# A change to a kernel

A Trainium2 kernel in raw Bass. Each change is traced through the code before it is run; then its result is given, and at the end why.

## The inputs

From the reference program:

~~~python
D_MODEL = 1024
BATCH = 1
SEQ = 256
DEPTH = 2
MLA_HEADS = 8
MLA_NOPE = 64
MLA_ROPE = 32
MLA_V = 64
MLA_QK = MLA_NOPE + MLA_ROPE
MLA_Q_RANK = 256
MLA_KV_RANK = 128
ROPE_THETA = 10000.0
Q_BLOCK = 128
MOBA_HEADS = 8
MOBA_HEAD_DIM = 64
MOBA_W = MOBA_HEADS * MOBA_HEAD_DIM
MOBA_BLOCK = 256
MOBA_TOPK = 3
MOBA_Q_CHUNK = 16
S5_GROUP = 16
S5_GROUPS = D_MODEL // S5_GROUP
S5_STATE = 64
S5_CHUNK = 128
DT_MIN = 1e-3
DT_MAX = 1e-1
D_FF = 4 * D_MODEL
EPS = 1e-6
N_EVEN = (DEPTH + 1) // 2
N_ODD = DEPTH // 2
IN_SIZES = [MLA_Q_RANK, MLA_KV_RANK, MLA_ROPE, MOBA_W, MOBA_W, MOBA_W]
IN_COLS = sum(IN_SIZES)
IN_SPLITS = [int(v) for v in np.cumsum(IN_SIZES)[:-1]]
MIX_WIDTH = MLA_HEADS * MLA_V + MOBA_W
DEPTH_2 = 1
D_MIX = D_MODEL
CONV_CH = D_MIX // 2
CONV_GROUPS = 8
CONV_K = 3
N_HEADS = 8
N_KV_HEADS = 2
HEAD_DIM = 64
ATTN_WIDTH = N_HEADS * HEAD_DIM
KV_WIDTH = N_KV_HEADS * HEAD_DIM
IN_WIDTH = 3 * CONV_CH + ATTN_WIDTH + 2 * KV_WIDTH
WINDOW = 128
BLOCK = 128
def setup_inputs(seed=0):
    out = dict(first_inputs(seed))
    for name, value in second_inputs(seed + 1).items():
        if name != "x":
            out[name + "_2"] = value
    return out
def setup_inputs(seed=0):
    import zlib
    import numpy as np
    out = dict(_drawn_inputs(seed))
    spreads = {}
    factors = {'mix_norm_g': 5.642,
     'g_cq': 8.0,
     'g_ckv': 8.0,
     'g_qn_mla': 8.0,
     'g_kn_mla': 8.0,
     'g_qn_moba': 8.0,
     'g_kn_moba': 8.0,
     'lam_re': 64.0,
     'lam_im': 30.368,
     'log_dt': 34.544,
     'b_re': 40.392,
     'b_im': 41.152,
     'c_re': 42.0,
     'c_im': 40.736,
     'b_ada_2': 3.953,
     'norm1_g_2': 2.674,
     'q_norm_g_2': 8.0,
     'k_norm_g_2': 8.0,
     'sinks_2': 200.0,
     'rel_bias_2': 11.591,
     'conv_out_g_2': 102.439,
     'attn_out_g_2': 100.492,
     'norm2_g_2': 30.16,
     'ffn_norm_g': 4.872,
     'peer_wq_2': 3.788,
     'peer_keys_2': 3.868,
     'peer_u_2': 4.853,
     'peer_v_2': 3.876}
    for name, (base, spread) in spreads.items():
        noise = np.random.default_rng([zlib.crc32(name.encode()), seed]).standard_normal(out[name].shape)
        drawn = base * np.exp(spread * noise) if base else spread * noise
        out[name] = jnp.asarray(drawn.astype(out[name].dtype))
    for name, factor in factors.items():
        out[name] = (out[name] * factor).astype(out[name].dtype)
    return out
~~~

## The kernel

This version passes the check below. Parts that the changes do not touch are left out, as marked.

~~~python
import math
from contextlib import ExitStack
import concourse.bass as bass
from concourse import mybir
import numpy as np
ALU = mybir.AluOpType
ACT = mybir.ActivationFunctionType
AX = mybir.AxisListType
F32 = mybir.dt.float32
F32R = mybir.dt.float32r
U32 = mybir.dt.uint32
I32 = mybir.dt.int32
NEG = -1.0e30
EPS = 1e-6
UNIT = 1024
NRAW = 4
CUT = 512
NHL = 4
# ... lines 19 to 21 left out
OFF_RING = 32768
OFF_XR = OFF_RING + NRAW * UNIT
OFF_GB = OFF_XR + 2048
OFF_HN = OFF_GB + 2048
OFF_SM = OFF_HN + 2048
# ... lines 27 to 38 left out
SML, SMN = small_layout()
OFF_ST = OFF_SM + SMN
NST = 420
WORDS = OFF_ST + NST
class Line:
    def __init__(self, eng, sem):
        self.eng, self.sem, self.n, self.todo, self.seen = eng, sem, 0, [], {}
        self.prev = None
    def wait(self, *after):
        for tok in after:
# ... lines 49 to 53 left out
            sem, val = tok
            if self.seen.get(id(sem), 0) < val:
                self.seen[id(sem)] = val
                self.todo.append(lambda s=sem, v=val: self.eng.wait_ge(s, v))
    def __call__(self, fn, *after, inc=True):
        self.wait(*after)
        if inc:
            self.n += 1
            self.todo.append(lambda: fn(self.eng).then_inc(self.sem, 1))
            self.prev = (self.sem, self.n)
            return self.prev
        self.todo.append(lambda: fn(self.eng))
        return None
    def dma(self, fn, sem, *after):
        self.wait(*after)
        self.todo.append(lambda: fn(self.eng).then_inc(sem, 16))
# ... lines 70 to 76 stand in the diff
        hth = ctx.enter_context(nc.sbuf_tensor("act_hi", [128, 2048], F32R))
        htl = ctx.enter_context(nc.sbuf_tensor("act_lo", [128, 2048], F32R))
        wh = ctx.enter_context(nc.sbuf_tensor("w_hi", [128, NHL * CUT], F32R))
        wl = ctx.enter_context(nc.sbuf_tensor("w_lo", [128, NHL * CUT], F32R))
        ps = [ctx.enter_context(nc.psum_tensor(f"ps{i}", [128, 512], F32)) for i in range(8)]
        sem = lambda n: ctx.enter_context(nc.semaphore(n))
        P = Line(nc.tensor, sem("pe_done"))
        D = Line(nc.vector, sem("dve_done"))
        A = Line(nc.scalar, sem("act_done"))
        G = Line(nc.gpsimd, sem("pool_done"))
        ring_sem = [sem(f"ring{i}") for i in range(NRAW)]
# ... lines 88 to 93 stand in the diff
            for d in dims:
                n *= d
            ap = ar[p0:p1, off:off + n]
            if len(dims) == 2:
                ap = ap.rearrange("p (a b) -> p a b", a=dims[0])
            elif len(dims) == 3:
                ap = ap.rearrange("p (a b c) -> p a b c", a=dims[0], b=dims[1])
            return ap
        def sm(name, p1=128):
            o, n = SML[name]
            return ar[0:p1, OFF_SM + o:OFF_SM + o + n]
        def B(ap, shape):
            return ap.to_broadcast(list(shape))
        def bank(i, *dims, off=0):
            n = 1
            for d in dims:
                n *= d
            ap = ps[i][:, off:off + n]
            if len(dims) == 2:
                ap = ap.rearrange("p (a b) -> p a b", a=dims[0])
            elif len(dims) == 3:
                ap = ap.rearrange("p (a b c) -> p a b c", a=dims[0], b=dims[1])
            return ap
        fr = [[] for _ in range(8)]
        st_at = [0]
        def stat(n):
            assert st_at[0] + n <= NST - 32
            o = OFF_ST + st_at[0]
            st_at[0] += n
            return o
# ... lines 124 to 131 stand in the diff
            ff += [("w_ff2", T["w_ff2"][layer, u], UNIT, 2) for u in range(32)]
# ... lines 133 to 141 stand in the diff
        plan += [("peer_u", T["peer_u"][u], UNIT, 2) for u in range(128)]
        plan += [("peer_v", T["peer_v"][u], UNIT, 2) for u in range(128)]
        raw_free = {}
        cuts = [(i, c) for i, x in enumerate(plan) for c in range(x[3])]
        hl_ready, hl_free = {}, {}
        at = dict(plan=0, made=0, taken=0)
        def raw(i):
            o = OFF_RING + (i % NRAW) * UNIT
            return ar[:, o:o + plan[i][2]], (ring_sem[i % NRAW], 16 * (i // NRAW + 1))
        def cut_weights(n):
            i, c = cuts[n]
            src, landed = raw(i)
            w = plan[i][2] // plan[i][3]
            src = src[:, c * w:(c + 1) * w]
            o = (n % NHL) * CUT
            free = hl_free.get(n - NHL)
            hi, lo = wh[:, o:o + w], wl[:, o:o + w]
# ... lines 159 to 162 left out
        def take(name):
            n = at["taken"]
            at["taken"] += 1
            i, c = cuts[n]
            assert plan[i][0] == name and i == at["plan"], (name, plan[i][0])
            if c == plan[i][3] - 1:
                at["plan"] += 1
            while at["made"] <= min(n + AHEAD, len(cuts) - 1):
                cut_weights(at["made"])
                at["made"] += 1
            o = (n % NHL) * CUT
            w = plan[i][2] // plan[i][3]
            return wh[:, o:o + w], wl[:, o:o + w], hl_ready[n], n
        def take_raw(name):
# ... lines 177 to 179 left out
            src, landed = raw(i)
            return src, landed, i
        def mms(lst, after=()):
            tok = None
            for k, (o, l, r, s, e) in enumerate(lst):
                tok = P(lambda eng, o=o, l=l, r=r, s=s, e=e: eng.matmul(o, l, r, start=s, stop=e),
                        *(after if k == 0 else ()), inc=(k == len(lst) - 1))
            return tok
        def p3(o, l, r, s, e):
            return [(o, l[0], r[0], s, False), (o, l[0], r[1], False, False), (o, l[1], r[0], False, e)]
        def tps(lst, after=()):
            tok = None
            for k, (o, i, idn) in enumerate(lst):
                tok = P(lambda eng, o=o, i=i, idn=idn: eng.transpose(o, i, idn),
                        *(after if k == 0 else ()), inc=(k == len(lst) - 1))
            return tok
        ident = sm("ident")
        xr = V(OFF_XR, 2, 1024)
        HH = hth[:, :].rearrange("p (a b) -> p a b", a=8)
        HL = htl[:, :].rearrange("p (a b) -> p a b", a=8)
        HQ = [(hth[:, 512 * q:512 * (q + 1)], htl[:, 512 * q:512 * (q + 1)]) for q in range(4)]
        def cut_act(hi, lo, src, *after):
            A(act(hi, src, ACT.Copy), *after)
            D(tt(lo, src, hi.bitcast(F32), ALU.subtract), A.prev, *after)
            return [A.prev, D.prev]
        hn = V(OFF_HN, 2, 1024)
        def tt(o, a, b, op):
            return lambda e: e.tensor_tensor(o, a, b, op)
        def ts(o, a, s1, s2, op0, op1=None):
            if op1 is None:
                return lambda e: e.tensor_scalar(o, a, s1, None, op0)
            return lambda e: e.tensor_scalar(o, a, s1, s2, op0, op1)
        def stt(o, a, s, b, op0, op1):
            return lambda e: e.scalar_tensor_tensor(out=o, in0=a, scalar=s, in1=b, op0=op0, op1=op1)
        def act(o, a, f, **k):
            return lambda e: e.activation(o, a, f, **k)
        def cp(o, a):
            return lambda e: e.tensor_copy(o, a)
        def rstd(ss, n, dst, *after):
            D(ts(dst, ss, 1.0 / n, EPS, ALU.mult, ALU.add), *after)
            A(act(dst, dst, ACT.Sqrt), D.prev)
            return D(lambda e: e.reciprocal(dst, dst), A.prev)
        norm_tp = {}
        def norm_T(gain, ready, at_raw, shift=None, extra=None, cut=True):
            hT = V(at_raw, 8, 256)
            free = P.prev
            toks, his = [], []
            so = stat(2)
# ... lines 228 to 230 left out
            sq = A.prev
# ... lines 232 to 237 left out
            for n in range(4):
                t, b = n // 2, n % 2
                half = slice(512 * b, 512 * b + 512)
# ... lines 241 to 245 left out
            for n in range(4):
# ... lines 247 to 249 left out
                dst = hT[sl]
# ... lines 251 to 256 left out
                if cut:
                    A(act(HH[sl], dst, ACT.Copy), D.prev, free)
                    his.append(A.prev)
                    toks.append(A.prev)
                    if n > 0:
                        low(n - 1)
                else:
                    toks.append(D.prev)
            if cut:
# ... lines 266 to 283 stand in the diff
                lst = []
                for kk in range(4):
                    k = 4 * c + kk
# ... lines 287 to 363 stand in the diff
        kv_r = A.prev
# ... lines 365 to 394 stand in the diff
                m = min(4, nh - 4 * b)
                tk = tps([(ps[bk][0:d, k * 128:(k + 1) * 128], src[:, (4 * b + k) * d:(4 * b + k + 1) * d], ident)
                          for k in range(m)], [ready, fr[bk]])
# ... lines 398 to 429 stand in the diff
                bk = u % 2
                sv, sp = sbuf(u), bank(bk, 2, K)
                war = tok[u - 5]["t"] if u >= 5 else None
                if c["bias"] is not None:
                    D(tt(sv, sp, c["bias"], ALU.add), tok[u]["s"], war)
                elif K == 128:
                    D(tt(sv, sp, B(sm("cmask").unsqueeze(1), [128, 2, 128]), ALU.add), tok[u]["s"], war)
                else:
                    D(tt(sv[:, :, 128:256], sp[:, :, 128:256], B(sm("cmask").unsqueeze(1), [128, 2, 128]), ALU.add),
# ... lines 439 to 471 left out
            def copy(u):
                bk = 2 + u % 2
                war = tok[u - 3]["o"] if u >= 3 else None
# ... lines 475 to 478 left out
            def values(u):
# ... lines 480 to 483 left out
                tok[u]["o"] = mms([(ps[bk][64 * h:64 * h + 64, 0:128], c["v"][h][kb], pt[:, h * nk + kb, :],
                                    kb == 0, kb == nk - 1) for h in range(2) for kb in range(nk)],
                                  [tok[u]["pt"], fr[bk]])
            def out_copy(u):
                bk = 4 + u % 2
                A(act(units[u]["o"], ps[bk][:, 0:128], ACT.Copy), tok[u]["o"])
                fr[bk] = [A.prev]
            stages = [scores, mask, exps, norm, turn, copy, values, out_copy]
            for step in range(n + len(stages) - 1):
# ... lines 493 to 500 stand in the diff
            qt, kt, d = ((qt1, kt1, 96), (qt2, kt2, 64))[fam]
            for hp in range(4):
                for t in range(2):
                    K = 128 * (t + 1)
                    hs = (2 * hp, 2 * hp + 1)
                    if fam == 0:
                        vv = [[kv4[:, kb, h, 64:128] for kb in range(2)] for h in hs]
                    else:
                        vv = [[proj[:, kb, 1440 + 64 * h:1504 + 64 * h] for kb in range(2)] for h in hs]
# ... lines 510 to 516 stand in the diff
                    xs = xr[:, t, 512 * j:512 * (j + 1)]
                    if gate is None:
                        D(tt(xs, bank(bk, 512), xs, ALU.add), tk)
                    else:
                        tmp = V(OFF_HN + 512 * t, 512)
                        D(tt(tmp, bank(bk, 512), gate[:, 512 * j:512 * (j + 1)], ALU.mult), tk)
                        D(tt(xs, tmp, xs, ALU.add), D.prev)
                    fr[bk] = [D.prev]
                lin_tok(wname, 512, (HH, HL), ready, done, 2 * j)
            return [D.prev, D.prev]
        oT_r = []
# ... lines 528 to 533 stand in the diff
        ct2 = ar[:, CO + 8:CO + 16]
        MT = OFF_ST + NST - 32
        modT = V(MT, 4, 8)
        gb = V(OFF_GB, 2, 1024)
        def ada_setup():
            A(act(ct2, sm("c"), ACT.Exp, scale=-1.0), got_in)
            D(ts(ct2, ct2, 1.0, None, ALU.add), A.prev)
            D(lambda e: e.reciprocal(ct2, ct2), D.prev)
# ... lines 542 to 548 left out
        def ada_fetch(n, *after):
            if n < ada_at["stop"]:
                A.dma(lambda e, n=n: e.dma_start(ada_slot(n), T["w_ada"][n]), ada_sem[n % 4], ada_used.get(n - 4),
# ... lines 552 to 576 left out
        def ada_use():
# ... lines 578 to 586 left out
            else:
# ... lines 588 to 590 left out
                b0 = OFF_SM + SML["bada"][0] + 8 * row + 2 * j
# ... lines 592 to 595 left out
        def cut_pair(src, n, *after):
            q = n % 4
            hi, lo = HQ[q]
# ... lines 599 to 601 left out
        def down(name, units, src_of, ready_of, ada=False):
# ... lines 603 to 606 left out
            for j in range(units // 2):
                (hi, lo), ok2 = nxt
                for m in range(2):
                    for hf in range(2):
                        h, l, ok, no = take(name)
                        lst = []
# ... lines 613 to 624 left out
        def ffn(layer, x_ready, war, ada=False, side=None):
# ... lines 626 to 660 left out
        def s5_prep(war):
# ... lines 662 to 665 left out
            A.dma(lambda e: e.dma_start(V(4096, 1024), T["b5"]), key_sem, war)
            A.dma(lambda e: e.dma_start(V(5120, 1024), T["c5"]), key_sem)
# ... lines 668 to 728 left out
            base = D(tt(ci, ci, den, ALU.mult), D.prev)
# ... lines 730 to 733 left out
            qr, qi, q1 = row(23), row(24), row(25)
# ... lines 735 to 773 left out
            for h in range(2):
                mask = sm("bones")[:, 64 * h:64 * h + 1]
                D(ts(W1[:, :, 16 * h:16 * h + 16], c1, mask, 64.0, ALU.mult, ALU.mult), D.prev)
                D(ts(W1n[:, :, 16 * h:16 * h + 16], c1, mask, -64.0, ALU.mult, ALU.mult), D.prev)
                D(ts(W2[:, :, 16 * h:16 * h + 16], c2, mask, -64.0, ALU.mult, ALU.mult), D.prev)
                yield
            S5["tab"] = D.prev
            S5["r"] = ex
        S5 = {}
        BTr, BTi = V(BO, 8, 128), V(BO + 1024, 8, 128)
        W1, W1n, W2 = V(WO, 32, 32), V(WO + 1024, 32, 32), V(WO + 2048, 32, 32)
# ... lines 785 to 795 stand in the diff
        tq = [dict() for _ in range(32)]
        def s5_in(q):
            c, j = q // 4, q % 4
            bk = q % 4
            rows = slice(32 * j, 32 * j + 32)
            bu[q] = mms([(bank(bk, 2, 256)[:, 0, :], BTr[rows, c, :], hT[rows, c, :], True, True),
                         (bank(bk, 2, 256)[:, 1, :], BTi[rows, c, :], hT[rows, c, :], True, True)],
                        [hr, tab_r, fr[bk]])
        def s5_turn(q):
# ... lines 805 to 838 stand in the diff
                           (yo, W2[:, q, :], a3, False, False), (yo, W2[:, q, :], a4, False, True)],
                          [tq[q]["a"], fr[yb] if j == 0 else None])
        def s5_gelu(q):
# ... lines 842 to 845 left out
            ds = sm("dskip")[:, c:c + 1]
# ... lines 847 to 857 left out
        for step in range(32 + delay[-1]):
# ... lines 859 to 862 left out
        for j in range(2):
# ... lines 864 to 866 left out
            def gates(t, bk, tk, j=j):
                s = V(OFF_HN + 512 * t, 512)
                A(act(s, bank(bk, 512), ACT.Sigmoid), tk, glu_free.get(t))
# ... lines 870 to 872 left out
                fr[bk] = [A.prev]
                xs = xr[:, t, 512 * j:512 * (j + 1)]
                D(tt(xs, xs, s, ALU.add), D.prev)
# ... lines 876 to 882 stand in the diff
        hr = norm_T(gsc, x_r, 20480, shift=modT[:, 0, :], extra=D.prev)
        WB = 16384
        A.dma(lambda e: e.dma_start(V(WB, 2048), T["wbias"]), key_sem, ff_last, x_r)
        A.dma(lambda e: e.dma_start(V(WB + 2048, 256), T["wmask"]), key_sem)
# ... lines 887 to 925 stand in the diff
                K = 128 * (t + 1)
                hs = (2 * hp, 2 * hp + 1)
                kh = hp // 2
                so = OFF_SM + SML["sinks"][0] + 2 * hp
                units.append(dict(K=K, q=[qt3[0:64, h, t * 128:(t + 1) * 128] for h in hs],
                                  k=[kt3[0:64, kh, 0:K]] * 2,
# ... lines 932 to 971 stand in the diff
        hr = norm_T(gsc, x_r, 20480, shift=modT[:, 2, :], extra=D.prev)
        X = V(0, 128, 256)
        QP, SCO = 28672, 24576
        qp = V(QP, 16, 256)
        scs = V(SCO, 2, 16, 128)
        att_all = [D.prev, A.prev, P.prev]
# ... lines 978 to 986 left out
        for b in range(4):
            src, landed, i = kw[b // 2]
# ... lines 989 to 1083 left out
        side = select()
        for j in range(NGA // 2):
            u_pair(j, side=side)
        for _ in side:
            pass
        it_r = picked["all"]
        iaT, ibT, gT_ = V(OFF_GB, 256), V(OFF_GB + 256, 256), V(OFF_GB + 512, 256)
# ... lines 1091 to 1094 left out
        iota = sm("iota")
# ... lines 1096 to 1104 left out
        for s in range(64):
            oa = V(OFF_HN + 1024 * (s % 2), 4, 128)
            ob = V(OFF_HN + 1024 * (s % 2) + 512, 4, 128)
            before = [it_r, oh_free.get(s - 2)]
            ia4 = B(iaT[:, 4 * s:4 * s + 4].unsqueeze(2), [128, 4, 128])
            D(tt(oa, ia4, B(iota.unsqueeze(1), [128, 4, 128]), ALU.is_equal), *before)
            made = [D.prev]
# ... lines 1112 to 1118 stand in the diff
                    made.append(A(act(ob[:, k, :], ob[:, k, :], ACT.Relu, bias=g1, scale=ng[:, s, k - 2:k - 1]), A.prev))
            bk = 2 + s % 4
            tk = mms([(bank(bk, 4, 128)[:, k, :], oa[:, k, :], ob[:, k, :], True, True) for k in range(4)],
                     made + [fr[bk]])
            oh_free[s] = tk
            spread_q.append((s, bk, tk))
# ... lines 1125 to 1131 left out
        tk = down("peer_v", 128, lambda j: V(512 * j, 512), lambda j: u_tok[j] if j >= NGA // 2 else spread)
        outd = out.rearrange("a (t p) d -> p (a t) d", p=128)
        for t in range(2):
# ... lines 1135 to 1140 left out
            A.dma(lambda e, t=t: e.dma_start(outd[:, t, :], xr[:, t, :]), out_sem, D.prev)
# ... lines 1142 to 1144 left out
        for i, (_, ap, words, _) in enumerate(plan):
            loads.dma(lambda e, ap=ap, i=i: e.dma_start(raw(i)[0], ap), ring_sem[i % NRAW], raw_free.get(i - NRAW))
        block = ctx.enter_context(nc.Block())
        @block.sync
        def _(e):
            loads.run()
        @block.scalar
        def _(e):
            A.run()
        @block.gpsimd
        def _(e):
            G.run()
        @block.vector
        def _(e):
            D.run()
        @block.tensor
        def _(e):
# ... lines 1162 to 1255 left out
    T = {}
# ... lines 1257 to 1259 left out
        T[name] = nc.dram_tensor(f"in_{name}", v.shape, _mybir.dt.from_np(v.dtype), kind="ExternalInput").ap()
# ... lines 1261 to 1264 left out
~~~

## The check

Each version is built for the chip and then run in the instruction-level simulator with its race detector on. The run must end, and the outputs must be finite and agree with the reference within bounds. A version can fail by a data race, a semaphore race, a deadlock, NaN or inf, wrong values, a read of memory that it has not written, or a refusal by the build. The simulator fills memory that was never written with NaN and refuses most reads of bytes that still belong to an earlier tile. The race detector takes semaphore waits and drains, with what follows from them, as order. Queue order serves between TensorE's matmuls and transposes, except in the row-tile case below; on another engine it does not order a compute instruction's write after an earlier compute instruction's read, whatever the distance. It also counts as data races, when nothing orders them, two engines on one PSUM bank and 32-partition quadrant, reads included; two matmuls from different row tiles of one tiling mode into one bank and quadrant; and two Pool instructions in which different Q7 cores both read or both write the same 16 partitions, the cores being counted from each operand's start partition. A wait on an engine's compute instruction covers its earlier compute instructions. Most reads of SBUF or PSUM bytes last written under another tensor's name are refused, padding included.

## Change 1, to the kernel above

~~~diff
--- before.py
+++ after.py
@@ -70,7 +70,7 @@
     def run(self):
         for t in self.todo:
             t()
-def build(nc, T, out):
+def build(nc, T, out, snap=None):
     ctx = ExitStack()
     with ctx:
         ar = ctx.enter_context(nc.sbuf_tensor("arena", [128, WORDS], F32))
@@ -88,6 +88,7 @@
         in_sem = sem("inputs")
         out_sem = sem("outputs")
         key_sem = sem("bias_in")
+        rank_sem = sem("rank_weights")
         ada_sem = [sem(f"ada{i}") for i in range(4)]
         def V(off, *dims, p0=0, p1=128):
             n = 1
@@ -124,8 +125,6 @@
         plan = []
         for j, n in enumerate((512, 512, 512, 416)):
             plan += [("w_in", T[f"w_in{j}"][u], 2 * n, 2) for u in range(4)]
-        plan += [("w_uq", T["w_uq"][u], 768, 2) for u in range(2)]
-        plan += [("w_ukv", T["w_ukv"], 1024, 2)]
         plan += [("w_o", T["w_o"][u], UNIT, 2) for u in range(8)]
         for layer in range(2):
             ff = [("w_ff1", T["w_ff1"][layer, u], UNIT, 2) for u in range(32)]
@@ -133,9 +132,9 @@
             plan += ff
             if layer == 0:
                 plan += [("w_glu", T["w_glu"][u], UNIT, 2) for u in range(16)]
-        plan += [("w_conv", T["w_conv"][u], UNIT, 2) for u in range(12)]
         plan += [("w_qkv", T["w_qkv0"][u], UNIT, 2) for u in range(4)]
         plan += [("w_qkv", T["w_qkv1"][u], 512, 2) for u in range(4)]
+        plan += [("w_conv", T["w_conv"][u], UNIT, 2) for u in range(12)]
         plan += [("w_out", T["w_out"][u], UNIT, 2) for u in range(8)]
         plan += [("peer_wq", T["peer_wq"][u], UNIT, 2) for u in range(16)]
         plan += [("keys", T["keys"][u], UNIT, 0) for u in range(2)]
@@ -266,18 +265,33 @@
                 low(3)
             return toks
         def lin_tok(name, n, lhs, ready, done, b0=0):
+            gen = lin_tok_steps(name, n, lhs, ready, done, b0)
+            for _ in gen:
+                pass
+            return P.prev
+        def weave(main, side):
+            for _ in main:
+                next(side, None)
+        def lin_tok_steps(name, n, lhs, ready, done, b0=0):
             bks = (b0, b0 + 1)
+            ready_of = ready if callable(ready) else lambda k: ready
             for k in range(8):
                 h, l, ok, no = take(name)
                 lst = []
                 for t in range(2):
                     lst += p3(bank(bks[t], n), [x[:, k, t * 128:(t + 1) * 128] for x in lhs], (h, l), k == 0, k == 7)
-                tk = mms(lst, [ok, ready] + ([fr[bks[0]], fr[bks[1]]] if k == 0 else []))
+                tk = mms(lst, [ok, ready_of(k)] + ([fr[bks[0]], fr[bks[1]]] if k == 0 else []))
                 hl_free[no] = tk
+                if k < 7:
+                    yield
             for t in range(2):
                 done(t, bks[t], tk)
-            return tk
+            yield
         def lin_T(name, bk, half, ready, free=()):
+            for _ in lin_T_steps(name, bk, half, ready, free):
+                pass
+            return P.prev
+        def lin_T_steps(name, bk, half, ready, free=()):
             for c in range(2):
                 h, l, ok, no = take(name)
                 h, l = [x.rearrange("p (k n) -> p k n", k=4) for x in (h, l)]
@@ -287,77 +301,84 @@
                     lst += p3(bank(bk, 2, 256)[:, half, :], (h[:, kk, :], l[:, kk, :]), (HH[:, k, :], HL[:, k, :]),
                               k == 0, k == 7)
                 hl_free[no] = mms(lst, [ok, ready] + list(free))
-            return hl_free[no]
+                yield
         A.dma(lambda e: e.dma_start(V(OFF_SM, SMN), T["small"]), in_sem)
         A.dma(lambda e: e.dma_start(xr, T["x"].rearrange("(t p) d -> p t d", p=128)), in_sem)
         A.dma(lambda e: e.dma_start(V(OFF_GB, 2048), T["gb"]), in_sem)
         got_in = (in_sem, 48)
+        RANK = 28800
+        G.dma(lambda e: e.dma_start(V(RANK, 2, 768), T["w_uq"].rearrange("k p n -> p k n")), rank_sem)
+        G.dma(lambda e: e.dma_start(V(RANK + 1536, 1024), T["w_ukv"]), rank_sem)
+        got_rank = (rank_sem, 32)
         for n, d in (("gqmla", 96), ("gqmoba", 64), ("qng", 64)):
             qg_r = D(ts(sm(n), sm(n), float(d) ** -0.5, None, ALU.mult), got_in)
         hT_r = norm_T(sm("mixg")[:, 0:8], [got_in, got_in], 22528)
         PROJ, QM, KV, KF, OO = 0, 3904, 5440, 7488, 9024
         QT1, KT1, QT2, KT2, SC = 11072, 13120, 15168, 17216, 19264
         proj = V(PROJ, 2, 1952)
-        pj_tok = []
-        for j, n in enumerate((512, 512, 512, 416)):
-            def done(t, bk, tk, j=j, n=n):
+        pj_tok = {}
+        def block(j, b0):
+            n = (512, 512, 512, 416)[j]
+            def done(t, bk, tk):
                 A(act(proj[:, t, 512 * j:512 * j + n], bank(bk, n), ACT.Copy), tk)
                 fr[bk] = [A.prev]
-            lin_tok("w_in", n, (HH, HL), hT_r, done, 2 * (j % 2))
-            pj_tok.append(A.prev)
-        def head_rstd(src, n, d, scratch, ready, eng=None):
-            so = stat(n)
-            r = ar[:, so:so + n]
-            D(tt(scratch, src, src, ALU.mult), ready)
-            D(lambda e: e.tensor_reduce(r, scratch, AX.X, ALU.add), D.prev)
-            return r, rstd(r, d, r, D.prev)
-        ctok = None
+                pj_tok[j] = A.prev
+            return lin_tok_steps("w_in", n, (HH, HL), hT_r, done, b0)
         cT = V(SC, 3, 256)
-        last = None
-        for t in range(2):
-            so = stat(2)
-            s2 = ar[:, so:so + 2]
-            A(act(V(SC + 768, 256), proj[:, t, 0:256], ACT.Square, accum_out=s2[:, 0:1]), pj_tok[0], A.prev)
-            A(act(V(SC + 1024, 128), proj[:, t, 256:384], ACT.Square, accum_out=s2[:, 1:2]), A.prev)
-            D(ts(s2[:, 0:1], s2[:, 0:1], 1.0 / 256, EPS, ALU.mult, ALU.add), A.prev)
-            D(ts(s2[:, 1:2], s2[:, 1:2], 1.0 / 128, EPS, ALU.mult, ALU.add), A.prev)
-            A(act(s2, s2, ACT.Sqrt), D.prev)
-            D(lambda e, s2=s2: e.reciprocal(s2, s2), A.prev)
-            D(ts(proj[:, t, 0:256], proj[:, t, 0:256], s2[:, 0:1], None, ALU.mult), D.prev)
-            D(ts(proj[:, t, 256:384], proj[:, t, 256:384], s2[:, 1:2], None, ALU.mult), D.prev)
-            tk = tps([(bank(2, 4, 128)[:, k, :], proj[:, t, k * 128:(k + 1) * 128], ident) for k in range(3)],
-                     [D.prev, fr[2]])
+        c_r = []
+        def c_norms():
+            so = stat(4)
+            s4 = ar[:, so:so + 4]
+            for t in range(2):
+                A(act(V(SC + 768, 256), proj[:, t, 0:256], ACT.Square, accum_out=s4[:, t:t + 1]), pj_tok[0], A.prev)
+                A(act(V(SC + 1024, 128), proj[:, t, 256:384], ACT.Square, accum_out=s4[:, 2 + t:3 + t]), A.prev)
+            yield
+            D(ts(s4[:, 0:2], s4[:, 0:2], 1.0 / 256, EPS, ALU.mult, ALU.add), A.prev)
+            D(ts(s4[:, 2:4], s4[:, 2:4], 1.0 / 128, EPS, ALU.mult, ALU.add))
+            A(act(s4, s4, ACT.Sqrt), D.prev)
+            rooted = A.prev
+            yield
+            D(lambda e: e.reciprocal(s4, s4), rooted)
+            r = D.prev
+            for t in range(2):
+                D(ts(proj[:, t, 0:256], proj[:, t, 0:256], s4[:, t:t + 1], None, ALU.mult), r)
+                D(ts(proj[:, t, 256:384], proj[:, t, 256:384], s4[:, 2 + t:3 + t], None, ALU.mult), r)
+            r = D.prev
+            yield
             gc = ar[:, OFF_SM + SML["gcq"][0]:OFF_SM + SML["gcq"][0] + 3]
-            D(tt(cT[:, :, t * 128:(t + 1) * 128], bank(2, 4, 128)[:, 0:3, :], B(gc.unsqueeze(2), [128, 3, 128]),
-                 ALU.mult), tk)
-            fr[2] = [D.prev]
-        CH = hth[:, 0:768].rearrange("p (a b) -> p a b", a=3)
-        CL = htl[:, 0:768].rearrange("p (a b) -> p a b", a=3)
-        ctok = cut_act(CH, CL, cT, D.prev, P.prev)
+            tk = {}
+            for t in range(2):
+                tk[t] = tps([(bank(4 + t, 4, 128)[:, k, :], proj[:, t, k * 128:(k + 1) * 128], ident) for k in range(3)],
+                            [r, fr[4 + t]])
+            yield
+            for t in range(2):
+                D(tt(cT[:, :, t * 128:(t + 1) * 128], bank(4 + t, 4, 128)[:, 0:3, :], B(gc.unsqueeze(2), [128, 3, 128]),
+                     ALU.mult), tk[t])
+                fr[4 + t] = [D.prev]
+            c_r.append(D.prev)
+        for _ in block(0, 0):
+            pass
+        side = c_norms()
+        weave(block(1, 2), side)
+        for _ in side:
+            pass
         qm = V(QM, 2, 768)
         kv = V(KV, 2, 1024)
         for k in range(2):
-            for hf in range(2):
-                h, l, ok, no = take("w_uq")
-                lst = []
-                for t in range(2):
-                    lst += p3(bank(2 + 2 * t + hf, 384), [x[:, k, t * 128:(t + 1) * 128] for x in (CH, CL)],
-                              (h, l), k == 0, k == 1)
-                tk = mms(lst, [ok, ctok] + fr[2] + fr[3] + fr[4] + fr[5])
-                hl_free[no] = tk
+            src = V(RANK + 768 * k, 768)
+            tk = mms([(bank(2 + 2 * t + hf, 384), cT[:, k, t * 128:(t + 1) * 128], src[:, 384 * hf:384 * hf + 384],
+                       k == 0, k == 1) for t in range(2) for hf in range(2)],
+                     [got_rank, c_r[0]] + fr[2] + fr[3] + fr[4] + fr[5])
         for t in range(2):
             for hf in range(2):
                 bk = 2 + 2 * t + hf
                 A(act(qm[:, t, hf * 384:(hf + 1) * 384], bank(bk, 384), ACT.Copy), tk)
                 fr[bk] = [A.prev]
         q_r = A.prev
+        src = V(RANK + 1536, 1024)
         for hf in range(2):
-            h, l, ok, no = take("w_ukv")
-            lst = []
-            for t in range(2):
-                lst += p3(bank(6 * t + hf, 512), [x[:, 2, t * 128:(t + 1) * 128] for x in (CH, CL)], (h, l), True, True)
-            tk = mms(lst, [ok, fr[hf], fr[6 + hf]])
-            hl_free[no] = tk
+            tk = mms([(bank(6 * t + hf, 512), cT[:, 2, t * 128:(t + 1) * 128], src[:, 512 * hf:512 * hf + 512],
+                       True, True) for t in range(2)], [got_rank, fr[hf], fr[6 + hf]])
             for t in range(2):
                 A(act(kv[:, t, hf * 512:(hf + 1) * 512], bank(6 * t + hf, 512), ACT.Copy), tk)
                 fr[6 * t + hf] = [A.prev]
@@ -365,30 +386,36 @@
         cosv = sm("cos").rearrange("p (t a d) -> p t a d", t=2, a=1)
         sinv = sm("sin").rearrange("p (t a d) -> p t a d", t=2, a=1)
         rtmp = [V(SC + 2048 + 256 * m, 2, 8, 16) for m in range(4)]
-        def rope(src, dst, nh, ready, war=None):
+        def rope(src, dst, nh, *after):
             c, s = B(cosv, [128, 2, nh, 16]), B(sinv, [128, 2, nh, 16])
             x1, x2 = src[:, :, :, 0:16], src[:, :, :, 16:32]
             m = [r[:, :, 0:nh, :] for r in rtmp]
-            D(tt(m[0], x1, c, ALU.mult), ready, war)
+            D(tt(m[0], x1, c, ALU.mult), *after)
             D(tt(m[1], x2, s, ALU.mult))
             D(tt(m[2], x1, s, ALU.mult))
             D(tt(m[3], x2, c, ALU.mult))
             D(tt(dst[:, :, :, 0:16], m[0], m[1], ALU.subtract), D.prev)
             return D(tt(dst[:, :, :, 16:32], m[2], m[3], ALU.add), D.prev)
-        q4 = qm.rearrange("p t (h d) -> p t h d", h=8)
-        rope(q4[:, :, :, 64:96], q4[:, :, :, 64:96], 8, q_r)
-        kf4 = V(KF, 2, 8, 96)
-        kr4 = proj[:, :, 384:416].rearrange("p t (a d) -> p t a d", a=1)
-        rope(kr4, kr4, 1, [pj_tok[0], D.prev])
-        kv4 = kv.rearrange("p t (h d) -> p t h d", h=8)
-        for t in range(2):
-            D(cp(kf4[:, t, :, 64:96], B(kr4[:, t, :, :], [128, 8, 32])), D.prev)
-            D(cp(kf4[:, t, :, 0:64], kv4[:, t, :, 0:64]), kv_r)
         sq = V(SC + 3072, 1536)
-        def scale_heads(src, n, d, ready):
-            r, _ = head_rstd(src, n, d, sq[:, 0:n * d].rearrange("p (a b) -> p a b", a=n), ready)
-            return D(tt(src, src, B(r.unsqueeze(2), [128, n, d]), ALU.mult), D.prev)
-        def heads_T(src, nh, d, t, dst, gain, ready):
+        hrot = [0]
+        def scale_heads(src, n, d, got, key, *after):
+            so = stat(n)
+            r = ar[:, so:so + n]
+            view = sq[:, 0:n * d].rearrange("p (a b) -> p a b", a=n)
+            A(act(view, src, ACT.Square), *after, sq_free[0])
+            squared = A.prev
+            yield
+            D(lambda e: e.tensor_reduce(r, view, AX.X, ALU.add), squared)
+            sq_free[0] = D.prev
+            D(ts(r, r, 1.0 / d, EPS, ALU.mult, ALU.add), D.prev)
+            A(act(r, r, ACT.Sqrt), D.prev)
+            rooted = A.prev
+            yield
+            D(lambda e: e.reciprocal(r, r), rooted)
+            got[key] = D(tt(src, src, B(r.unsqueeze(2), [128, n, d]), ALU.mult), D.prev)
+        sq_free = [None]
+        def heads_T(src, nh, d, t, dst, gain, ready, got, key):
+            held = None
             for b in range((nh + 3) // 4):
                 bk = 2 + (hrot[0] % 4)
                 hrot[0] += 1
@@ -398,32 +425,53 @@
                 A(act(dst[0:d, 4 * b:4 * b + m, t * 128:(t + 1) * 128],
                       ps[bk][0:d, 0:m * 128].rearrange("p (a b) -> p a b", a=m), ACT.Copy, scale=gain), tk, qg_r)
                 fr[bk] = [A.prev]
-            return A.prev
-        hrot = [0]
+                got[key] = A.prev
+                yield
+        q4 = qm.rearrange("p t (h d) -> p t h d", h=8)
+        kf4 = V(KF, 2, 8, 96)
+        kr4 = proj[:, :, 384:416].rearrange("p t (a d) -> p t a d", a=1)
+        kv4 = kv.rearrange("p t (h d) -> p t h d", h=8)
         qt1, kt1, qt2, kt2 = V(QT1, 8, 256), V(KT1, 8, 256), V(QT2, 8, 256), V(KT2, 8, 256)
-        qtk = scale_heads(V(QM, 16, 96), 16, 96, D.prev)
-        ktk = scale_heads(V(KF, 16, 96), 16, 96, D.prev)
-        for t in range(2):
-            heads_T(V(QM + 768 * t, 768), 8, 96, t, qt1, sm("gqmla", 96), qtk)
-            r1 = heads_T(V(KF + 768 * t, 768), 8, 96, t, kt1, sm("gkmla", 96), ktk)
-        for t in range(2):
-            for which, dst, g in ((0, qt2, "gqmoba"), (1, kt2, "gkmoba")):
-                src = proj[:, t, 416 + 512 * which:928 + 512 * which]
-                tk = scale_heads(src.rearrange("p (a b) -> p a b", a=8), 8, 64, [pj_tok[3], D.prev])
-                r2 = heads_T(src, 8, 64, t, dst, sm(g, 64), tk)
+        prep = {}
+        def mla_prep():
+            rope(kr4, kr4, 1, pj_tok[0], c_r[0])
+            r = D.prev
+            for t in range(2):
+                A(act(kf4[:, t, :, 64:96], B(kr4[:, t, :, :], [128, 8, 32]), ACT.Copy), r)
+                A(act(kf4[:, t, :, 0:64], kv4[:, t, :, 0:64], ACT.Copy), kv_r)
+            kf_r = A.prev
+            rope(q4[:, :, :, 64:96], q4[:, :, :, 64:96], 8, q_r, D.prev)
+            r = D.prev
+            yield
+            yield from scale_heads(V(KF, 16, 96), 16, 96, prep, "k1", kf_r)
+            yield
+            yield from scale_heads(V(QM, 16, 96), 16, 96, prep, "q1", r)
+            yield
+            for t in range(2):
+                yield from heads_T(V(KF + 768 * t, 768), 8, 96, t, kt1, sm("gkmla", 96), prep["k1"], prep, "kt1")
+            for t in range(2):
+                yield from heads_T(V(QM + 768 * t, 768), 8, 96, t, qt1, sm("gqmla", 96), prep["q1"], prep, "qt1")
+        def moba_prep():
+            for which, dst, g in ((1, kt2, "gkmoba"), (0, qt2, "gqmoba")):
+                for t in range(2):
+                    src = proj[:, t, 416 + 512 * which:928 + 512 * which]
+                    yield from scale_heads(src.rearrange("p (a b) -> p a b", a=8), 8, 64, prep, (which, t), pj_tok[2])
+                    yield
+                    yield from heads_T(src, 8, 64, t, dst, sm(g, 64), prep[which, t], prep, "t2")
         def attention(units, ready):
             n = len(units)
+            base = ATT_ST
             tok = [dict() for _ in units]
-            DN = V(ATT_ST, n, 2)
-            NM = V(ATT_ST + 2 * n, n, 2)
-            SE = V(ATT_ST + 4 * n, n, 2)
-            sbuf = lambda u: V(ATT_ST + 128 + 512 * (u % 5), 2, units[u]["K"])
-            pbuf = lambda u: V(ATT_ST + 2688 + 512 * (u % 3), units[u]["K"] // 64, 128)
+            DN = V(base, n, 2)
+            NM = V(base + 2 * n, n, 2)
+            SE = V(base + 4 * n, n, 2)
+            sbuf = lambda u: V(base + 128 + 512 * (u % 5), 2, units[u]["K"])
+            pbuf = lambda u: V(base + 2688 + 512 * (u % 3), units[u]["K"] // 64, 128)
             def scores(u):
                 c = units[u]
                 bk = u % 2
                 tok[u]["s"] = mms([(bank(bk, 2, c["K"])[:, h, :], c["q"][h], c["k"][h], True, True) for h in range(2)],
-                                  [ready, fr[bk]])
+                                  [ready(u), fr[bk]])
             def mask(u):
                 c = units[u]
                 K = c["K"]
@@ -493,8 +541,10 @@
                 for k in range(len(stages) - 1, -1, -1):
                     if 0 <= step - k < n:
                         stages[k](step - k)
-            return A.prev
-        ATT_ST = SC
+                att_r[0] = A.prev
+                yield
+        att_r = [None]
+        ATT_ST = 24576
         oT = V(OO, 8, 256)
         units = []
         for fam in range(2):
@@ -510,7 +560,28 @@
                     units.append(dict(K=K, q=[qt[0:d, h, t * 128:(t + 1) * 128] for h in hs],
                                       k=[kt[0:d, h, 0:K] for h in hs], v=vv, bias=None, sink=None,
                                       o=oT[:, 4 * fam + hp, t * 128:(t + 1) * 128]))
-        att = attention(units, [r1, r2, kv_r, pj_tok[3], got_in])
+        def att_ready(u):
+            if u < 8:
+                return [prep["kt1"], prep["qt1"], kv_r, got_in]
+            return [prep["t2"], pj_tok[3], got_in]
+        def mixer0():
+            yield from mla_prep()
+            moba = moba_prep()
+            steps = attention(units, att_ready)
+            for step in range(8):
+                next(steps)
+                for _ in range(3):
+                    next(moba, None)
+                yield
+            for _ in moba:
+                pass
+            yield from steps
+        side = mixer0()
+        weave(block(2, 6), side)
+        weave(block(3, 6), side)
+        for _ in side:
+            pass
+        att = att_r[0]
         def mix_out(wname, ready, gate=None):
             for j in range(2):
                 def done(t, bk, tk, j=j):
@@ -528,6 +599,7 @@
         for c in range(4):
             oT_r += cut_act(HH[:, 2 * c:2 * c + 2, :], HL[:, 2 * c:2 * c + 2, :], oT[:, 2 * c:2 * c + 2, :], att, P.prev)
         x_r = mix_out("w_o", oT_r)
+        if snap: snap("x1", nc, A, D, V(OFF_XR, 2048))
         EO, BO, WO, CI = 16384, 8192, 10240, 13312
         CO = stat(16)
         cond = ar[:, CO:CO + 8]
@@ -785,11 +857,16 @@
         side = s5_prep([att, x_r[1]])
         x_r, ff_last = ffn(0, x_r, att, ada=64, side=side)
         assert next(side, None) is None and "tab" in S5
+        if snap: snap("x2", nc, A, D, V(OFF_XR, 2048))
         tab_r, e_ready, r_ap = S5["tab"], S5["e"], S5["r"]
         hr = norm_T(sm("mixg")[:, 8:16], x_r, 6144, extra=e_ready, cut=False)
         hT = V(6144, 8, 256)
-        def sc5(q, k):
-            return V(2048 * (q % 3) + 256 * k, 256)
+        def ring5(base, n, m):
+            return lambda q: [V(b + 256 * k, 256) for b in [base[q % m]] for k in range(n)]
+        turned = ring5([0, 1024], 4, 2)
+        vbuf = ring5([2048, 2560], 2, 2)
+        hbuf = ring5([3072, 3584], 2, 2)
+        backed = ring5([4096, 5120, CI], 4, 3)
         pe_c = {}
         ybank = [4, 5]
         bu = {}
@@ -805,34 +882,38 @@
             bk = q % 4
             er, ei = Er[:, q, :], Ei[:, q, :]
             br, bi = bank(bk, 2, 256)[:, 0, :], bank(bk, 2, 256)[:, 1, :]
-            a1, a2, a3, a4, v1, v2, h1, h2 = [sc5(q, k) for k in range(8)]
-            war = pe_c.get(q - 3)
+            a1, a2, a3, a4 = turned(q)
+            v1, v2 = vbuf(q)
+            war = tq[q - 2]["v"] if q > 1 else ff_last
             D(tt(a1, br, er, ALU.mult), bu[q], e_ready, war)
             D(tt(a2, bi, ei, ALU.mult))
             D(tt(a3, bi, er, ALU.mult))
             D(tt(a4, br, ei, ALU.mult))
             fr[bk] = [D.prev]
             dm = D.prev
-            G(tt(v1, a1, a2, ALU.add), dm, war)
+            G(tt(v1, a1, a2, ALU.add), dm, tq[q - 2]["h"] if q > 1 else None)
             G(tt(v2, a3, a4, ALU.subtract))
             tq[q]["v"] = G.prev
         def s5_scan(q):
-            v1, v2, h1, h2 = [sc5(q, k) for k in range(4, 8)]
+            v1, v2 = vbuf(q)
+            h1, h2 = hbuf(q)
             rb = B(r_ap[:, q:q + 1], [128, 256])
-            D(lambda e: e.tensor_tensor_scan(h1, rb, v1, 0.0, ALU.mult, ALU.add), tq[q]["v"])
+            D(lambda e: e.tensor_tensor_scan(h1, rb, v1, 0.0, ALU.mult, ALU.add), tq[q]["v"],
+              tq[q - 2]["a"] if q > 1 else None)
             D(lambda e: e.tensor_tensor_scan(h2, rb, v2, 0.0, ALU.mult, ALU.add))
             tq[q]["h"] = D.prev
         def s5_back(q):
             er, ei = Er[:, q, :], Ei[:, q, :]
-            a1, a2, a3, a4, v1, v2, h1, h2 = [sc5(q, k) for k in range(8)]
-            D(tt(a1, h1, er, ALU.mult), tq[q]["h"], tq[q]["v"])
+            a1, a2, a3, a4 = backed(q)
+            h1, h2 = hbuf(q)
+            D(tt(a1, h1, er, ALU.mult), tq[q]["h"], pe_c.get(q - 3))
             D(tt(a4, h2, er, ALU.mult))
-            G(tt(a2, h2, ei, ALU.mult), tq[q]["h"])
+            G(tt(a2, h2, ei, ALU.mult), tq[q]["h"], pe_c.get(q - 3))
             G(tt(a3, h1, ei, ALU.mult))
             tq[q]["a"] = [D.prev, G.prev]
         def s5_out(q):
             c, j = q // 4, q % 4
-            a1, a2, a3, a4 = [sc5(q, k) for k in range(4)]
+            a1, a2, a3, a4 = backed(q)
             yb = ybank[c % 2]
             yo = ps[yb][32 * j:32 * j + 32, 0:256]
             pe_c[q] = mms([(yo, W1[:, q, :], a1, True, False), (yo, W1n[:, q, :], a2, False, False),
@@ -876,7 +957,9 @@
                 glu_free[t] = D.prev
             lin_tok("w_glu", 512, (HH, HL), g_tok, vals, 0 if j == 0 else 4)
             tk = lin_tok("w_glu", 512, (HH, HL), g_tok, gates, 2)
+        if snap: snap("x3", nc, A, D, V(OFF_XR, 2048))
         x_r, ff_last = ffn(1, [D.prev, D.prev], [tk, D.prev], ada=96)
+        if snap: snap("x4", nc, A, D, V(OFF_XR, 2048)); snap("gb", nc, A, D, V(OFF_GB, 2048)); snap("modT", nc, A, D, V(MT, 32))
         gs = stat(8)
         gsc = ar[:, gs:gs + 8]
         D(stt(gsc, modT[:, 1, :], 1.0, sm("n1g"), ALU.add, ALU.mult), D.prev)
@@ -887,39 +970,45 @@
         wb_in = (key_sem, 64)
         wb = V(WB, 8, 256)
         wb_r = D(tt(wb, wb, B(V(WB + 2048, 256).unsqueeze(1), [128, 8, 256]), ALU.add), wb_in)
-        CV = 0
-        cw = sm("convw").rearrange("p (j c) -> p j c", j=3)
-        cps = []
-        cvT = V(CV, 12, 256)
-        for j in range(6):
-            bk = j % 2
-            for m in range(2):
-                tk = lin_T("w_conv", bk, m, hr, fr[bk] if m == 0 else ())
-            A(act(cvT[:, 2 * j:2 * j + 2, :], bank(bk, 2, 256), ACT.Copy), tk, ff_last, x_r)
-            fr[bk] = [A.prev]
-            cps.append(A.prev)
         pj2 = V(4096, 2, 768)
         pj2_t = []
         for j, n in enumerate((512, 256)):
             def done(t, bk, tk, j=j, n=n):
-                A(act(pj2[:, t, 512 * j:512 * j + n], bank(bk, n), ACT.Copy), tk)
+                A(act(pj2[:, t, 512 * j:512 * j + n], bank(bk, n), ACT.Copy), tk, ff_last, x_r)
                 fr[bk] = [A.prev]
-            hT_free = lin_tok("w_qkv", n, (HH, HL), hr, done, 2 * j)
+            lin_tok("w_qkv", n, (HH, HL), hr, done, 2 * j)
             pj2_t.append(A.prev)
+        CV, YC = 0, 14336
+        cw = sm("convw").rearrange("p (j c) -> p j c", j=3)
+        cvT = V(CV, 12, 256)
+        cv = lambda k: cvT[:, k, :]
+        yT = V(YC, 4, 256)
+        y_r = {}
+        def conv_chunk(c, ready):
+            cg, hh, bg = cv(3 * c), cv(3 * c + 1), cv(3 * c + 2)
+            y = yT[:, c, :]
+            G(tt(cg, cg, hh, ALU.mult), ready)
+            D(ts(y, cg, cw[:, 2, c:c + 1], None, ALU.mult), G.prev)
+            D(stt(y[:, 1:256], cg[:, 0:255], cw[:, 1, c:c + 1], y[:, 1:256], ALU.mult, ALU.add), D.prev)
+            D(stt(y[:, 2:256], cg[:, 0:254], cw[:, 0, c:c + 1], y[:, 2:256], ALU.mult, ALU.add), D.prev)
+            y_r[c] = G(tt(y, y, bg, ALU.mult), D.prev)
+        def conv_steps():
+            for j in range(6):
+                bk = 6 + j % 2
+                for m in range(2):
+                    for _ in lin_T_steps("w_conv", bk, m, hr, fr[bk] if m == 0 else ()):
+                        yield
+                A(act(cvT[:, 2 * j:2 * j + 2, :], bank(bk, 2, 256), ACT.Copy), P.prev, ff_last, x_r)
+                fr[bk] = [A.prev]
+                ready = A.prev
+                yield
+                if j in (1, 2, 4, 5):
+                    conv_chunk({1: 0, 2: 1, 4: 2, 5: 3}[j], ready)
         sq = V(12288, 1536)
-        sq_ = sq
         KT3, QT3 = 6144, 7168
         qt3, kt3 = V(QT3, 8, 256), V(KT3, 2, 256)
-        for t in range(2):
-            src = pj2[:, t, 0:512]
-            tk = scale_heads(src.rearrange("p (a b) -> p a b", a=8), 8, 64, [pj2_t[0], D.prev])
-            heads_T(src, 8, 64, t, qt3, sm("qng", 64), tk)
-            src = pj2[:, t, 512:640]
-            tk = scale_heads(src.rearrange("p (a b) -> p a b", a=2), 2, 64, [pj2_t[1], D.prev])
-            r3 = heads_T(src, 2, 64, t, kt3, sm("kng", 64), tk)
         OO2 = 9216
         oT2 = V(OO2, 4, 256)
-        ATT_ST = 24576
         units = []
         for hp in range(4):
             for t in range(2):
@@ -932,40 +1021,53 @@
                                   v=[[pj2[:, kb, 640 + 64 * kh:704 + 64 * kh] for kb in range(2)]] * 2,
                                   bias=wb[:, 2 * hp:2 * hp + 2, 128 * (1 - t):256], sink=ar[:, so:so + 2],
                                   o=oT2[:, hp, t * 128:(t + 1) * 128]))
-        att = attention(units, [r3, wb_r, hr])
-        cv = lambda k: cvT[:, k, :]
-        YC = 14336
-        yT = V(YC, 4, 256)
-        cv_tok = []
+        def window():
+            sq_free[0] = [ff_last, x_r]
+            for t in range(2):
+                q = pj2[:, t, 0:512]
+                yield from scale_heads(q.rearrange("p (a b) -> p a b", a=8), 8, 64, prep, ("q", t), pj2_t[0])
+                yield
+                k = pj2[:, t, 512:640]
+                yield from scale_heads(k.rearrange("p (a b) -> p a b", a=2), 2, 64, prep, ("k", t), pj2_t[1])
+                yield
+                yield from heads_T(q, 8, 64, t, qt3, sm("qng", 64), prep["q", t], prep, "q3")
+                yield from heads_T(k, 2, 64, t, kt3, sm("kng", 64), prep["k", t], prep, "k3")
+            yield from attention(units, lambda u: [prep["q3"], prep["k3"], wb_r])
+        side = window()
+        weave(conv_steps(), side)
+        hT_free = P.prev
+        for _ in side:
+            pass
+        att = att_r[0]
+        w_ready = {}
         def group_rms(c, src, gain, sq_at, *after):
-            s2 = V(sq_at, 256)
-            D(tt(s2, src, src, ALU.mult), *after)
-            bk = c % 2
-            tk = mms([(bank(bk, 256), sm("bones"), s2, True, True)], [D.prev, fr[bk]])
-            D(ts(s2, bank(bk, 256), 1.0, EPS, ALU.mult, ALU.add), tk)
+            s2 = V(sq_at, 2, 256)
+            A(act(s2, src, ACT.Square), *after)
+            bk = (c // 2) % 2
+            tk = mms([(bank(bk, 2, 256)[:, m, :], sm("bones"), s2[:, m, :], True, True) for m in range(2)],
+                     [A.prev, fr[bk]])
+            yield
+            D(ts(s2, bank(bk, 2, 256), 1.0, EPS, ALU.mult, ALU.add), tk)
             fr[bk] = [D.prev]
-            yield
             A(act(s2, s2, ACT.Sqrt), D.prev)
-            D(lambda e: e.reciprocal(s2, s2), A.prev)
-            D(tt(src, src, s2, ALU.mult), D.prev)
-            D(ts(src, src, gain, None, ALU.mult), D.prev)
-            cv_tok.extend(cut_act(HH[:, c, :], HL[:, c, :], src, D.prev, hT_free))
-        for c in range(4):
-            cg, hh, bg = cv(3 * c), cv(3 * c + 1), cv(3 * c + 2)
-            y = yT[:, c, :]
-            D(tt(cg, cg, hh, ALU.mult), cps[5], D.prev)
-            D(ts(y, cg, cw[:, 2, c:c + 1], None, ALU.mult), D.prev)
-            D(stt(y[:, 1:256], cg[:, 0:255], cw[:, 1, c:c + 1], y[:, 1:256], ALU.mult, ALU.add), D.prev)
-            D(stt(y[:, 2:256], cg[:, 0:254], cw[:, 0, c:c + 1], y[:, 2:256], ALU.mult, ALU.add), D.prev)
-            y_r = D(tt(y, y, bg, ALU.mult), D.prev)
-        gens = [group_rms(c, yT[:, c, :], sm("convg")[:, c:c + 1], 3072 + 256 * c, y_r) for c in range(4)]
-        gens += [group_rms(4 + c, oT2[:, c, :], sm("attng")[:, c:c + 1], 10240 + 256 * c, att) for c in range(4)]
-        for k in range(len(gens) + 1):
-            if k < len(gens):
-                next(gens[k])
-            if k > 0:
-                next(gens[k - 1], None)
-        x_r = mix_out("w_out", cv_tok, gate=gb[:, 0, :])
+            rooted = A.prev
+            yield
+            D(lambda e: e.reciprocal(s2, s2), rooted)
+            r = D.prev
+            for m in range(2):
+                D(stt(src[:, m, :], src[:, m, :], gain[:, m:m + 1], s2[:, m, :], ALU.mult, ALU.mult), r)
+            A(act(HH[:, c:c + 2, :], src, ACT.Copy), D.prev, hT_free)
+            hi = A.prev
+            yield
+            D(tt(HL[:, c:c + 2, :], src, HH[:, c:c + 2, :].bitcast(F32), ALU.subtract), hi, hT_free)
+            w_ready[c] = w_ready[c + 1] = [hi, D.prev]
+        gens = [group_rms(c, yT[:, c:c + 2, :], sm("convg")[:, c:c + 2], 3072 + 256 * c, y_r[c], y_r[c + 1])
+                for c in (0, 2)]
+        gens += [group_rms(4 + c, oT2[:, c:c + 2, :], sm("attng")[:, c:c + 2], 10240 + 256 * c, att) for c in (0, 2)]
+        while gens:
+            gens = [g for g in gens if next(g, 1) is None]
+        x_r = mix_out("w_out", lambda k: w_ready[k], gate=gb[:, 0, :])
+        if snap: snap("x5", nc, A, D, V(OFF_XR, 2048))
         gs = stat(8)
         gsc = ar[:, gs:gs + 8]
         D(stt(gsc, modT[:, 3, :], 1.0, sm("n2g"), ALU.add, ALU.mult), D.prev)
@@ -1112,7 +1214,9 @@
             for k in range(4):
                 n = 4 * s + k
                 g1 = gT_[:, n:n + 1]
-                if k < 2:
+                if k == 0:
+                    made.append(D(ts(ob[:, k, :], iota, ibT[:, n:n + 1], g1, ALU.is_equal, ALU.mult), *before))
+                elif k == 1 or k == 2 and s % 2:
                     made.append(G(ts(ob[:, k, :], iota, ibT[:, n:n + 1], g1, ALU.is_equal, ALU.mult), *before))
                 else:
                     A(act(ob[:, k, :], iota, ACT.Abs, bias=nib[:, s, k - 2:k - 1]), *before)
~~~

### Trace

1. Hunks in diff order.
   - `snap=None` hooks; new semaphore `rank_sem`.
   - `plan` loses `w_uq`/`w_ukv` and puts `w_qkv` before `w_conv`.
   - `lin_tok` and `lin_T` become generators, with `weave`.
   - Low-rank weights go by Pool DMA to `RANK = 28800`. `block(j, b0)` and `c_norms` (banks 4, 5) replace the straight code.
   - The low-rank products become plain F32 matmuls (banks 2-5, then 0, 1, 6, 7).
   - `scale_heads`, `heads_T` (banks 2-5) and `attention` become generators, and `ATT_ST` moves to 24576.
   - `mixer0` interleaves `mla_prep`, `moba_prep` and attention with blocks 2 and 3 (banks 6, 7).
   - S5 buffers are split into rings `turned`, `vbuf`, `hbuf`, `backed`.
   - Layer 2: qkv first, convolution on banks 6/7 woven with `window`, `group_rms` in pairs.
   - The one-hot work is rebalanced over D, G and A.

2. Weight order. Does `take` still meet the plan? `w_in` has 4 units of two cuts per block, and a block takes 8. `w_o` follows, since `w_uq`/`w_ukv` are no longer taken. `w_qkv` now precedes `w_conv` in both plan and code. No side generator calls `take`, so `assert plan[i][0] == name` holds.

3. Space at 28800. `w_uq` covers 28800..30336 and `w_ukv` 30336..31360, under `OFF_RING = 32768`. Attention ends at 24576 + 2688 + 3·512 = 28800 exactly, and its statistics need 6·16 = 96 words of the 128 before `sbuf`. No overlap. `got_rank = (rank_sem, 32)` asks for the total of two DMAs of 16, so no partial count can satisfy it.

4. `c_norms`. Are the two `ts` on `s4` racing, the second having no wait? Columns 0:2 and 2:4 are disjoint; the first waits for `A.prev`, on the same queue ahead of the second. The square root waits for `D.prev`, the later of the two. Transposes use banks 4, 5 while block 1 uses 2, 3. The products then wait on `fr[2]`..`fr[5]`, which block 1 and the `cT` copies set. F32 operands are used in other matmuls here, such as `bones`. Sound.

5. `sq` at 22336..23872 overlaps the old normalised `hT` (22528..24576), which D's low parts read. The first Square waits on `kf_r`, an A token behind `r`, a D token later than those reads. Closed.

6. `mixer0` starts. `mla_prep` yields 1 + 2 + 1 + 2 + 1 + 8 = 15 times; blocks 2 and 3 drive 8 side steps each. Attention therefore begins on the 16th, when `pj_tok[2]` exists. `prep["t2"]` is first read by `scores(8)` at step 8, after `for _ in moba: pass`. No missing key.

7. Banks shared by `heads_T` and attention. `heads_T` picks `bk = 2 + (hrot[0] % 4)`; attention's `copy` uses `2 + u % 2` and `out_copy` uses `4 + u % 2`. Is a bank protected between attention's producer and its reader? `fr[bk]` holds the last reader already issued. In `out_copy` it is set only after the read, one step later than `values`. A `heads_T` issued between them waits only on the older `fr[bk]`.

8. Count the interleaving. Each `moba_prep` trip has two yields in `scale_heads`, one more, then two in `heads_T`: period 5. Transpose batches fall on calls 4, 5, 9, 10, 14, 15, 19, 20. With three calls after each attention step, step s runs calls 3s+1..3s+3:
   - calls 4, 5: step 1;
   - call 9: step 2; call 10: step 3;
   - calls 14, 15: step 4;
   - calls 19, 20: step 6.

   `mla_prep` used `hrot` 0..7, so these batches have 8..15 and banks 2, 3, 4, 5, 2, 3, 4, 5.

9. Step 6 by hand. Stage `values` has index 6, so `values(0)` runs at step 6; it writes the bank `out_copy(0)` reads, bank 4. `out_copy(0)` has index 7 and is issued at step 7. Between them call 19 (`hrot` 14) transposes moba queries into `ps[4][0:64, 0:512]`, with waits `[ready, fr[bk]]`, and `fr[4]` predates `values(0)`. PE runs it after `values(0)` in program order. `out_copy(0)` then executes `A(act(units[u]["o"], ps[bk][:, 0:128], ACT.Copy), tok[u]["o"])` and finds transposed queries in rows 0..63 where head 0's output was.

10. Does anything order or save this? No second copy of the output exists. On A, the `heads_T` copy comes before `out_copy(0)` and has waited for the transposes, so the accesses are ordered: PE write, PE write, A read, A read. TensorE matmuls start and complete in program order, as the Trainium skill's TensorE page says. No race on this bank; the values are simply replaced, on every schedule. Bank 5 at call 20 is safe: `values(1)` comes at step 7 and waits on `fr[5]`.

11. The same at step 4. `turn(0)` has index 4 and `copy(0)` index 5. Call 14 (`hrot` 12) uses bank 2 in between, overwriting partitions 0..63 of unit 0's transposed probabilities. The body of `turn` and the engine of `copy` are left out. If `copy` runs on A, the A-side `heads_T` copy orders it and the result is wrong values. If it runs on D, its read would have no order against call 14's write, a race. The printed lines do not settle which.

12. Size of the error. Unit 0 covers tokens 0..127 of MLA head 0 (and head 1's probabilities too). Moba queries normalised with an eightfold gain stand in place of averaged values and go through `w_o` into the residual. That is finite, written data and not a rounding difference.

13. S5 rings. `turned` waits for `tq[q - 2]["v"]`, `vbuf` for `["h"]`, `hbuf` for `["a"]`, `backed` for `pe_c.get(q - 3)`: each names the readers of its slot. The delays between stages are left out.

14. Layer 2. `cvT` 0..3072, squares 3072..4096, `pj2` 4096..5632, `sq` 12288..13824, `yT` 14336..15360 and `wb` from 16384 stay apart. Convolution banks 6/7 do not meet `heads_T` or attention banks. `window` finishes its `heads_T` calls before attention starts, so the fault of step 9 does not recur. In the one-hot work every writer of `ob` takes `*before`, directly or through `A.prev`.

15. Weighing. The overwrite of bank 4 between `values(0)` and `out_copy(0)` is certain and ordered, giving wrong but finite output. The bank 2 overwrite adds wrong values too, and would be a data race only if the unseen `copy` is on the Vector engine. The forecast is a failure by wrong values, with a race as the second possibility.

Verdict before the run: it gives wrong values (chance of passing: 5 in 100).

### Result

The version failed with a data race.

~~~text
PsumBankConflict: PSUM bank conflict (core 0): DVE READ(ps0) and the earlier PE WRITE(ps0) both use PSUM bank 0, partitions 0-31, and nothing orders them: the earlier instruction is PE instruction #3780 and engine DVE is only synchronized with PE instructions through #3776.
Prior Instruction I-15653 :  PE Matmult out=[dt.float32@ps0_set+256:[[512, 128], [1, 256]]] in=[dt.float32@arena_set+10496:[[44379, 128], [1, 256]], dt.float32@arena_set+43392:[[44379, 128], [1, 128]]] start_tensor_calc=True stop_tensor_calc=True tile_size=(128, 128) tile_position=(0, 0)  update:S[pe_done]++1
Current Instruction I-8165 : DVE TensorScalarPtr wait:S[pe_done]>=585 out=[dt.float32@arena_set+3072:[[44379, 128], [1, 512]]] in=[dt.float32@ps0_set:[[512, 128], [1, 512]], 1, 0.000001] op0=AluOpType.mult reverse0=False op1=AluOpType.add reverse1=False apply_transpose=False is_tensor_scalar_addr=False is_scalar_tensor_tensor=False is_tensor_tensor_scan=False negate_second_output=False  update:S[dve_done]++1
~~~

## Trying a fix

The DVE TensorScalar writing 3072 reads `ps0` for generator `c` = 0. PE #3780 writes `ps0` at +256 from 10496 = 10240 + 256, the second square of `c` = 4. `bk = (c // 2) % 2` gives banks 0, 1, 0, 1, but the changed `while gens` loop starts all four generators before any reads its sums or renews `fr[bk]`. DVE waits only for its own products. The repair here is to give four open generators four banks; 2 and 3 are free after attention, guarded by `fr`. The same slip stands in steps 8, 9 and 11: `moba_prep` transposes enter banks 2 and 4 between attention's producer and reader. Banks 6 and 7 are free there, since blocks 2 and 3 have been issued by the first attention step.

~~~diff
--- before.py
+++ after.py
@@ -415,8 +415,7 @@
             got[key] = D(tt(src, src, B(r.unsqueeze(2), [128, n, d]), ALU.mult), D.prev)
         sq_free = [None]
-        def heads_T(src, nh, d, t, dst, gain, ready, got, key):
-            held = None
+        def heads_T(src, nh, d, t, dst, gain, ready, got, key, bks=(2, 3, 4, 5)):
             for b in range((nh + 3) // 4):
-                bk = 2 + (hrot[0] % 4)
+                bk = bks[hrot[0] % len(bks)]
                 hrot[0] += 1
                 m = min(4, nh - 4 * b)
@@ -458,5 +457,5 @@
                     yield from scale_heads(src.rearrange("p (a b) -> p a b", a=8), 8, 64, prep, (which, t), pj_tok[2])
                     yield
-                    yield from heads_T(src, 8, 64, t, dst, sm(g, 64), prep[which, t], prep, "t2")
+                    yield from heads_T(src, 8, 64, t, dst, sm(g, 64), prep[which, t], prep, "t2", (6, 7))
         def attention(units, ready):
             n = len(units)
@@ -1044,5 +1043,5 @@
             s2 = V(sq_at, 2, 256)
             A(act(s2, src, ACT.Square), *after)
-            bk = (c // 2) % 2
+            bk = c // 2
             tk = mms([(bank(bk, 2, 256)[:, m, :], sm("bones"), s2[:, m, :], True, True) for m in range(2)],
                      [A.prev, fr[bk]])
~~~

The four square sums now lie in banks 0 to 3, each guarded by its last reader, and `mix_out` waits on the renewed `fr` entries. The moba transposes alternate between banks 6 and 7, which attention never writes, so unit 0 keeps its probabilities and output. No space or semaphore total changes. What remains is a fault hidden behind the first, in the left-out S5 stages, the one-hot work or the final values. A pass is the likelier outcome. Chance of passing: 83 in 100.

The patched version passed the check.

In the passing run the check found no race and no deadlock, and the outputs agreed with the reference within its bounds; the patched version was not run on a chip. Separate banks cure the conflict. The repairs to `group_rms` and to `heads_T` ran together, so no run tests the `heads_T` one alone. That attention "never writes" banks 6 and 7 is likely: the bodies of `turn` and `values` are left out. Given up: the moba transposes rotate over two banks, not four. The four `group_rms` generators are still open together, and `moba_prep` is still interleaved with attention.

## Why change 1 failed

The rule is printed with the check, and the Trainium skill's PSUM page agrees: two engines on one bank and quadrant need an order. In the kernel before, the read and `fr[bk] = [D.prev]` came before the first `yield`, so the next generator on that bank found the reader registered. Bank 1, shared by c = 2 and c = 6, had the same flaw.

A chip is exposed too: the PSUM page reports `PSUM_COLLISION` and wrong data, and c = 4 can also overwrite sums not yet read.

The trace in hindsight. Step 14 was incomplete. It cleared layer 2 from arena ranges, the convolution and `window`, and never took `group_rms` through a round, though step 1 had noted it "in pairs". It did not ask whether `fr[bk]` protects the banks there. This is the same late registration of a reader that step 7 questioned for `heads_T`.

Step 15 ranked wrong values first because of that omission. Step 12 is also wrong in one detail: `heads_T` applies the gain in its copy out of PSUM, `scale=gain`, so the transposed queries left in bank 4 are normalised but carry no eightfold gain.

The counts of steps 6 to 9 hold on recount: 15 yields, call 19 in step 6, `hrot` 14, bank 4, before `out_copy(0)` in step 7. That second fault is likely real, but no run isolates it; the detector stopped on the race instead. The patched version lacks it: there `moba_prep` passes `(6, 7)` to `heads_T`, while the bank numbers printed for attention are 0 to 5.

To carry over. When straight code becomes generators stepped in rounds, list the PSUM bank of every live generator and check that each bank's reader is recorded before another generator fetches that bank's free token.
